# A change to a kernel

A Trainium2 kernel in raw Bass. Each change is traced through the code before it is run; then its result is given, and at the end why.

## The inputs

From the reference program:

~~~python
D_MODEL = 1024
BATCH = 1
SEQ = 1024
DEPTH = 1
D_MIX = D_MODEL
HEAD_DIM = 64
D_HYENA = D_MIX // 2
D_FOURIER = D_MIX - D_HYENA
N_HYENA_HEADS = D_HYENA // HEAD_DIM
N_FOURIER_GROUPS = D_FOURIER // HEAD_DIM
N_MIX_HEADS = N_HYENA_HEADS + N_FOURIER_GROUPS
D_IN_PROJ = 3 * D_HYENA + D_FOURIER
SHORT_CONV = 3
FILTER_EMB = 33
FILTER_BANDS = (FILTER_EMB - 1) // 2
FILTER_ORDER = 64
N_INNER_MLPS = 2
DECAY_FAST_PCT = 0.3
DECAY_SLOW_PCT = 1.5
DECAY_TARGET = 1e-2
N_GROUPS = 4
EXPERTS_PER_GROUP = 8
N_EXPERTS = N_GROUPS * EXPERTS_PER_GROUP
TOP_K = 2
D_EXPERT = D_MODEL // 2
MOE_BLOCK = 128
EPS = 1e-6
CHUNK = 64
BAND_CHUNKS = 9
ATTN_HEADS = 8
ATTN_WIDTH = ATTN_HEADS * HEAD_DIM
POOL_WINDOWS = (2, 4, 8, 16)
POOL_GROUPS = len(POOL_WINDOWS)
POOL_WIDTH = D_MODEL // 2
POOL_GROUP_DIM = POOL_WIDTH // POOL_GROUPS
MAX_REL_DIST = 256
N_REL = 2 * MAX_REL_DIST + 1
D_FF = 2816
CONV_WIDTH = 3
N_BRANCH = 2
_drawn_inputs = setup_inputs
def setup_inputs(seed=0):
    out = dict(first_inputs(seed))
    for name, value in second_inputs(seed + 1).items():
        if name != "x":
            out[name + "_2"] = value
    return out
def setup_inputs(seed=0):
    import zlib
    import numpy as np
    out = dict(_drawn_inputs(seed))
    spreads = {}
    factors = {'f_b_in': 3.695,
     'f_freq': 3.945,
     'b_group': 5.377,
     'b_router': 4.203,
     'b_gate_2': 8.0,
     'rel_bias_2': 6.346,
     'conv_b_2': 6.838}
    for name, (base, spread) in spreads.items():
        noise = np.random.default_rng([zlib.crc32(name.encode()), seed]).standard_normal(out[name].shape)
        drawn = base * np.exp(spread * noise) if base else spread * noise
        out[name] = jnp.asarray(drawn.astype(out[name].dtype))
    for name, factor in factors.items():
        out[name] = (out[name] * factor).astype(out[name].dtype)
    return out
~~~

## The kernel

This version passes the check below. Parts that the changes do not touch are left out, as marked.

~~~python
from contextlib import ExitStack, contextmanager
import numpy as np
import concourse.bass as bass
from concourse import mybir
ALU = mybir.AluOpType
ACT = mybir.ActivationFunctionType
AX_X = mybir.AxisListType.X
F32 = mybir.dt.float32
I32 = mybir.dt.int32
F32R = mybir.dt.float32r
P = 128
SEQ = 1024
D = 1024
TT = SEQ // P
# ... lines 15 to 19 left out
HEAD = 64
# ... lines 21 to 23 left out
F_ORDER = 64
HALF = SEQ // 2
JT = HALF // P
TWO_PI = 2.0 * np.pi
QUART = HALF // 2
GROUPS = 4
PER_GROUP = 8
EXPERTS = GROUPS * PER_GROUP
D_EXPERT = 512
CAP = 88
# ... lines 34 to 40 stand in the diff
RAW_SLOTS = OWN_SLOTS + TT * D // UNIT
SPLIT_SLOTS = 4
def _units():
# ... lines 44 to 49 left out
UNITS = _units()
# ... lines 51 to 60 left out
KEYS = BAND + CHUNK
KEY_TILES = KEYS // P
REL = 256
EXT = P + KEYS - 1
WINDOWS = (2, 4, 8, 16)
# ... lines 66 to 81 left out
def col(params, name, i, rows=P):
# ... lines 83 to 87 left out
        self.sem = sem
# ... lines 89 to 102 left out
class SplitRing:
# ... lines 104 to 113 left out
    def place(self, s, use):
        return (self.first_raw if isinstance(use, int) and use == 0 else self.raw)[s]
    def load(self, engine, s, use, source, first=False):
        if not first:
            engine.wait_ge(self.rest_done[s], use)
        engine.dma_start(self.place(s, use), source).then_inc(self.raw_in[s], 16)
    def high(self, act, s, use, first=False):
# ... lines 121 to 123 left out
        self.nc.scalar.activation(self.high_part[:, s], self.place(s, use), ACT.Copy).then_inc(self.high_done[s], 1)
    def rest(self, dve, s, use):
        dve.wait_ge(self.high_done[s], use + 1)
        self.nc.vector.tensor_tensor(self.rest_part[:, s], self.place(s, use), self.high_part[:, s].bitcast(F32), ALU.subtract) \
            .then_inc(self.rest_done[s], 1)
# ... lines 129 to 132 left out
class WideProduct:
    def __init__(self, nc, m, mem, name, xT, weight, raw, raw_in, ps):
        def sb(part, shape):
            return mem.enter_context(nc.sbuf_tensor(f"{name}_{part}", shape, F32R))
        self.nc, self.xT, self.weight, self.raw, self.ps = nc, xT, weight, raw, ps
# ... lines 138 to 145 left out
    def load(self, engine):
        for k in range(2, KT):
            engine.dma_start(self.raw[k], self.weight[k * P:(k + 1) * P, :]).then_inc(self.raw_in[k], 16)
# ... lines 149 to 164 left out
    def tile_product(self, pe, t, free, count, between=None):
        pe.wait_ge(self.x_rest, t + 1)
        if t >= 2:
            pe.wait_ge(free, count)
# ... lines 169 to 180 left out
def quarter_rows(A, n, a):
    rows = A["half_tables"][n, a * 2 * P:(a + 1) * 2 * P, 0:QUART]
# ... lines 183 to 211 left out
def project_first(nc, m, A, hT, filt):
    with ExitStack() as mem:
        sem = m.sem
# ... lines 215 to 220 left out
        weights = A["w_in"][0].rearrange("(k p) n -> p k n", p=P)
        ps = mem.enter_context(nc.psum_tensor("proj_ps", [P, PAIRS, 2, BANK], F32))
# ... lines 223 to 247 left out
        def _(sp):
# ... lines 249 to 270 left out
            for par in range(2):
                for phase in range(2):
                    at = 4 * par + 2 * phase
                    rows = A["decay"][par * HALF:(par + 1) * HALF, :].rearrange("(a p s) c -> p s a c", p=P, s=2)
                    sp.dma_start(filt.decay[:, at:at + 2, :], rows[:, phase, :, :]).then_inc(filt.decay_in, 16)
# ... lines 276 to 282 left out
        def _(pe):
# ... lines 284 to 311 left out
            def taps(n):
# ... lines 313 to 317 left out
                rows = slice(n % 2 * F_ORDER, (n % 2 + 1) * F_ORDER)
# ... lines 319 to 498 left out
def transform_mixes(nc, m, A, filt):
    with ExitStack() as mem:
        def sb(name, shape, dt=F32):
            return mem.enter_context(nc.sbuf_tensor(name, shape, dt))
        sem = m.sem
# ... lines 504 to 513 left out
        ps = mem.enter_context(nc.psum_tensor("mix_ps", [P, 8, BANK], F32))
# ... lines 515 to 577 left out
        def place(n):
# ... lines 579 to 738 left out
        def _(act):
# ... lines 740 to 768 left out
            for i in range(2):
                nc.scalar.activation(mids[:, i, :], ps[:, 4, 0:HT], ACT.Copy, scale=float((1 - 2 * i) / np.sqrt(SEQ * HEAD))).then_inc(mid_kept, 1)
# ... lines 771 to 820 left out
        def _(dve):
# ... lines 822 to 853 left out
            terms = znat[:].rearrange("p (q i) c -> p q i c", q=2)
# ... lines 855 to 889 left out
            def head_rstd(i):
                here = slice(i * QUART, (i + 1) * QUART)
                nc.vector.reciprocal(rstd[:, here], rstd[:, here]).then_inc(rstd_done, 1)
# ... lines 893 to 903 left out
def head_norm_route(nc, m, A):
    with ExitStack() as mem:
        def sb(name, shape, dt=F32):
            return mem.enter_context(nc.sbuf_tensor(name, shape, dt))
        sem = m.sem
        router = m.router
# ... lines 910 to 929 left out
        router.w = sb("router_w", [P, KT, P // 2])
# ... lines 931 to 952 left out
        logitT_kept = sem("logitT_kept")
        pick_done = sem("router_pick_done")
# ... lines 955 to 962 stand in the diff
            for t in range(TT):
                sp.dma_start(m.res[:, t, :], A["x"][0, t * P:(t + 1) * P, :]).then_inc(m.x_in, 16)
            router.load(sp, A)
            sp.dma_start(g_col[:], A["norm2_g"].rearrange("o (p k) -> p (o k)", p=P)).then_inc(g_col_in, 16)
            sp.wait_ge(w_rest_done, KT)
            sp.dma_start(g_row, A["norm2_g"].to_broadcast([P, D])).then_inc(g_in, 16)
            experts = ExpertSources(A)
            sp.dma_start(m.early_raw[:, 0, :], experts.source(*UNITS[0])).then_inc(m.expert_raw_in[0], 16)
            for t in range(TT):
                if t == TT - 2:
                    sp.wait_ge(x_rest_done, TT)
                    for i in range(1, 5):
                        place = m.early_raw[:, i, :]
                        sp.dma_start(place.rearrange("p (f n) -> p f n", n=D) if UNITS[i][1] >= 4 else place,
                                     experts.source(*UNITS[i])) \
                            .then_inc(m.expert_raw_in[i], 16)
# ... lines 979 to 987 stand in the diff
            pool.wait_ge(router.loaded, 112)
            pool.wait_ge(g_col_in, 16)
            nc.gpsimd.tensor_tensor(router.w[:, :, 0:NL], router.w[:, :, 0:NL],
                                    g_col[:].unsqueeze(2).to_broadcast([P, KT, NL]), ALU.mult).then_inc(router_scaled, 1)
        @block.tensor
        def _(pe):
# ... lines 994 to 1037 left out
            def logits_across(t):
# ... lines 1039 to 1044 left out
                H = P // 2
# ... lines 1046 to 1049 left out
            def logits(t):
# ... lines 1051 to 1056 left out
                nc.tensor.matmul(ps_l[:, t * NL:(t + 1) * NL], logitT[:], router_pick[:], start=True, stop=True) \
                    .then_inc(router.logit_mm, 1)
# ... lines 1059 to 1071 left out
        def _(act):
# ... lines 1073 to 1096 left out
            def keep_logits(t):
                act.wait_ge(logitT_mm, t + 1)
                if t:
                    act.wait_ge(router.logit_mm, t)
# ... lines 1101 to 1118 left out
        def _(dve):
# ... lines 1120 to 1140 left out
            def reciprocal_root(t):
                dve.wait_ge(tile_rms, t + 1)
                nc.vector.reciprocal(norm_rstd[:, t:t + 1], rms[:, t:t + 1]).then_inc(tile_rstd, 1)
                dve.wait_ge(tile_rstd, t + 1)
            def norm(t):
                if t < TT - 1:
                    reciprocal_root(t)
                if t >= 2:
                    dve.wait_ge(stored[t % 2], 16 * (t // 2))
# ... lines 1150 to 1160 left out
            nc.vector.reciprocal(rstd[:, BANK:SEQ], rstd[:, BANK:SEQ]).then_inc(rstd_done, 1)
# ... lines 1162 to 1169 left out
            def take_logits(t):
                dve.wait_ge(router.logit_mm, t + 1)
                nc.vector.scalar_tensor_tensor(out=router.logits[:, t, :], in0=ps_l[:, t * NL:(t + 1) * NL],
                                               scalar=norm_rstd[:, t:t + 1], in1=router.b[:], op0=ALU.mult,
# ... lines 1174 to 1177 left out
                t = TT - 1
                nc.vector.tensor_copy(hT[:, t % 2, :, :].rearrange("p (b k) c -> p b (k c)", b=2), ps_t[:]).then_inc(hT_done, 1)
# ... lines 1180 to 1185 stand in the diff
                if t + 2 < TT:
                    tile_rest(t + 2)
# ... lines 1188 to 1190 left out
                    take_logits(t - 1)
                norm(t)
            take_logits(TT - 1)
def first_mixer(nc, m, A):
    m.w_out_in = [m.sem(f"w_out_in{k}") for k in range(KT)]
    at = nc.sbuf_base + -nc.sbuf_base % 32 + ExpertWeights.FIRST[0] * UNIT * 4
    m.early_raw = nc.alloc_sbuf_tensor_at("expert_early_raw", [P, len(ExpertWeights.FIRST), UNIT], F32, offset=at)
    with nc.sbuf_tensor("K", [P, 2, 2, JT, BANK], F32) as m.K:
        with nc.sbuf_tensor("mixT", [P, KT, SEQ], F32) as m.mixT:
            at = nc.sbuf_base + -nc.sbuf_base % 32
            m.head_spread_r = nc.alloc_sbuf_tensor_at("head_spread_r", [NH, KT, P], F32R, offset=at)
            m.head_rstd = nc.alloc_sbuf_tensor_at("head_rstd", [NH, SEQ], F32, offset=at + SEQ * 4)
            m.head_rstd_high = nc.alloc_sbuf_tensor_at("head_rstd_high", [NH, SEQ], F32R, offset=at + 2 * SEQ * 4)
            m.head_rstd_rest = nc.alloc_sbuf_tensor_at("head_rstd_rest", [NH, SEQ], F32R, offset=at + 3 * SEQ * 4)
            with nc.sbuf_tensor("zT", [P, HT, SEQ], F32) as m.zT:
                with nc.sbuf_tensor("hT1_high", [P, KT, SEQ], F32R) as high, \
                        nc.sbuf_tensor("hT1_rest", [P, KT, SEQ], F32R) as rest, ExitStack() as mem:
                    filt = Filter(nc, m, mem)
                    project_first(nc, m, A, (high, rest), filt)
                transform_mixes(nc, m, A, filt)
            head_norm_route(nc, m, A)
class Router:
    def __init__(self, nc, m, mem):
        def sb(name, shape, dt=F32):
            return mem.enter_context(nc.sbuf_tensor(name, shape, dt))
        self.b = sb("router_b", [P, NL])
        self.before = sb("before", [P, P])
        self.idx = sb("index_row", [P, 2, EXPERTS])
# ... lines 1219 to 1224 stand in the diff
        self.blank = m.sem("router_w_blank")
    def load(self, sp, A):
        sp.wait_ge(self.blank, 1)
        sp.dma_start(self.w[:, :, 0:NL], A["w_router"].rearrange("(p k) n -> p k n", p=P)).then_inc(self.loaded, 16)
        sp.dma_start(self.b[:], A["b_router"].to_broadcast([P, NL])).then_inc(self.loaded, 16)
        sp.dma_start(self.before[:], A["before"]).then_inc(self.loaded, 16)
        sp.dma_start(self.idx[:], A["index_rows"].to_broadcast([P, 2, EXPERTS])).then_inc(self.loaded, 16)
        sp.dma_start(self.limits[:], A["limits"].to_broadcast([P, FULL_BLOCKS - 1])).then_inc(self.loaded, 16)
        sp.dma_start(self.count[:], A["count_row"].to_broadcast([P, CAP])).then_inc(self.loaded, 16)
        sp.dma_start(self.tokens[:], A["token_ids"]).then_inc(self.loaded, 16)
# ... lines 1235 to 1243 left out
class ExpertWeights(ExpertSources):
# ... lines 1245 to 1259 left out
    def place(self, s, i):
        place = self.raw[s]
        return place.rearrange("p (f n) -> p f n", n=D) if i >= 4 else place
    def load(self, engine, n):
        if n >= RAW_SLOTS:
            engine.wait_ge(self.rest_done, n - RAW_SLOTS + 1)
        e, i = UNITS[n]
        engine.dma_start(self.place(n % RAW_SLOTS, i), self.source(e, i)).then_inc(self.raw_in[n % RAW_SLOTS], 16)
    def high(self, act, n):
        act.wait_ge(self.raw_in[n % RAW_SLOTS], 16 * (n // RAW_SLOTS + 1))
        if n >= SPLIT_SLOTS:
            act.wait_ge(self.used, n - SPLIT_SLOTS + 1)
        self.nc.scalar.activation(self.high_part[:, n % SPLIT_SLOTS, :], self.raw[n % RAW_SLOTS], ACT.Copy) \
            .then_inc(self.high_done, 1)
    def rest(self, dve, n):
        dve.wait_ge(self.high_done, n + 1)
        s = n % SPLIT_SLOTS
        self.nc.vector.tensor_tensor(self.rest_part[:, s, :], self.raw[n % RAW_SLOTS],
                                     self.high_part[:, s, :].bitcast(F32), ALU.subtract).then_inc(self.rest_done, 1)
    def parts(self, s, at):
        return self.high_part[:, s, at:at + BANK], self.rest_part[:, s, at:at + BANK]
class CombinedRows:
# ... lines 1282 to 1284 left out
    def load(self, sp, t):
        sp.dma_start(self.m.res[:, t, :], self.m.mixed_dram[t * P:(t + 1) * P, :]).then_inc(self.tile_in[t], 16)
class Rows:
    SLOTS = 3
    def __init__(self, nc, m, mem):
        self.nc, self.m = nc, m
        self.data = mem.enter_context(nc.sbuf_tensor("rows", [CAP, self.SLOTS, D], F32))
        self.blank = m.sem("rows_blank")
        self.landed = [m.sem(f"rows_in{s}") for s in range(self.SLOTS)]
    def take(self, pool, s, ids):
        pool.indirect_dma_start(self.data[:, s, :], None, self.m.hn_dram, bass.IndirectOffsetOnAxis(ap=ids, axis=0),
                                bounds_check=SEQ - 1, oob_is_err=False).then_inc(self.landed[s], 16)
def route(nc, m, A, router, weights, rows):
    with ExitStack() as mem:
        def sb(name, shape, dt=F32):
            return mem.enter_context(nc.sbuf_tensor(name, shape, dt))
        sem = m.sem
        before, idx, limits, ps = router.before, router.idx, router.limits, router.ps
# ... lines 1303 to 1305 left out
        gexp = sb("gexp", [P, TT, GROUPS])
        gmask = sb("gmask", [P, TT, GROUPS])
        pg = sb("pg", [P, TT])
# ... lines 1309 to 1312 left out
        top = sb("top", [P, 2, TT])
        diff = sb("diff", [P, TT])
# ... lines 1315 to 1321 stand in the diff
        excl = sb("excl", [P, EXPERTS])
        r_of = sb("r_of", [P, 2, TT])
        e_of = sb("e_of", [P, 2, TT])
        s_of = sb("s_of", [P, 2, TT])
# ... lines 1326 to 1337 stand in the diff
        gdiff_done = sem("gdiff_done")
        gexp_done = sem("gexp_done")
# ... lines 1340 to 1345 stand in the diff
        weights_placed = sem("row_weights_placed")
        weight_mm = sem("row_weight_mm")
        ids_done = sem("row_ids_done")
        gather_begun = sem("first_gather_begun")
        steps = Steps(sem("route_steps"))
# ... lines 1351 to 1382 stand in the diff
        @block.scalar
        def _(act):
            act.wait_ge(gdiff_done, 1)
            nc.scalar.activation(gexp[:], gdiff[:], ACT.Exp).then_inc(gexp_done, 1)
            act.wait_ge(diff_done, 1)
            nc.scalar.activation(ratio[:], diff[:], ACT.Exp).then_inc(ratio_done, 1)
            for n in range(SPLIT_SLOTS - 1):
                weights.high(act, n)
        @block.vector
        def _(dve):
            def step(instruction):
                steps.end(instruction)
                steps.wait(dve)
            def wide(a, n):
                return a.unsqueeze(2).to_broadcast([P, TT, n])
            def over_tiles(a, n):
                return a.unsqueeze(1).to_broadcast([P, TT, n])
            def first_of(mask_out, values, largest, n):
# ... lines 1401 to 1403 left out
                step(nc.vector.tensor_reduce(first[:], c, AX_X, ALU.min))
                step(nc.vector.tensor_tensor(mask_out, over_tiles(idx[:, 0, 0:n], n), wide(first[:], n), ALU.is_equal))
            group = logits[:, :, 0:GROUPS]
# ... lines 1407 to 1417 stand in the diff
                                         logits[:, :, GROUPS:NL].rearrange("p t (g e) -> p t g e", g=GROUPS), in_group, ALU.mult))
            step(nc.vector.tensor_reduce(sel[:], both[:].rearrange("p t (g e) -> p t e g", g=GROUPS), AX_X, ALU.add))
            for slot in range(2):
                step(nc.vector.tensor_reduce(top[:, slot, :], sel[:], AX_X, ALU.max))
                first_of(hot[:, slot], sel[:], top[:, slot, :], PER_GROUP)
                if slot == 0:
                    step(nc.vector.scalar_tensor_tensor(out=sel[:], in0=hot[:, 0], scalar=NEG, in1=sel[:],
                                                        op0=ALU.mult, op1=ALU.add))
            nc.vector.tensor_tensor(diff[:], top[:, 1, :], top[:, 0, :], ALU.subtract).then_inc(diff_done, 1)
            for slot in range(2):
# ... lines 1428 to 1440 stand in the diff
                step(nc.vector.tensor_tensor(prod.rearrange("p s t e -> p (s t) e"), chosen, table, ALU.mult))
                step(nc.vector.tensor_reduce(out[:], prod, AX_X, ALU.add))
            picked(e_of, idx[:, 1, :].unsqueeze(1).to_broadcast(pairs + [EXPERTS]))
            dve.wait_ge(rank_mm, 1)
            step(nc.vector.tensor_copy(rank[:], ps[:, 1, 0:(TT + 1) * EXPERTS].rearrange("p (t e) -> p t e", t=TT + 1)))
            n_lim = FULL_BLOCKS - 1
            step(nc.vector.tensor_tensor(over, rank[:, TT, :].unsqueeze(2).to_broadcast([P, EXPERTS, n_lim]),
                                         limits[:].unsqueeze(1).to_broadcast([P, EXPERTS, n_lim]), ALU.is_gt))
            step(nc.vector.tensor_reduce(n_over[:], over, AX_X, ALU.add))
            step(nc.vector.tensor_tensor_scan(incl[:], m.ones[:, 0:EXPERTS], n_over[:], 0.0, ALU.mult, ALU.add))
# ... lines 1451 to 1458 left out
            step(nc.vector.tensor_tensor(blk[:], s_of[:], full[:], ALU.add))
            step(nc.vector.tensor_tensor(blk[:], blk[:], e_of[:], ALU.subtract))
            step(nc.vector.tensor_scalar(blk[:], blk[:], float(EXPERTS - 1), None, ALU.add))
            step(nc.vector.scalar_tensor_tensor(out=blk[:], in0=full[:], scalar=1.0, in1=blk[:], op0=ALU.min,
                                                op1=ALU.mult))
            step(nc.vector.tensor_tensor(blk[:], blk[:], e_of[:], ALU.add))
            step(nc.vector.scalar_tensor_tensor(out=r_of[:], in0=full[:], scalar=-float(CAP), in1=r_of[:],
                                                op0=ALU.mult, op1=ALU.add))
            nc.vector.tensor_tensor(at_row[:].rearrange("p s t c -> p (s t) c"),
# ... lines 1468 to 1504 stand in the diff
            return mem.enter_context(nc.sbuf_tensor(name, shape, dt))
        sem = m.sem
# ... lines 1507 to 1509 left out
        rows, rows_in = taken.data, taken.landed
        x_high = sb("x_high", [P, KT, CAP], F32R)
        x_rest = sb("x_rest", [P, KT, CAP], F32R)
        act_out = sb("gate_act", [CAP, D_EXPERT])
# ... lines 1514 to 1560 left out
        def silu(act):
            nc.scalar.activation(act_out[:], ps_gate[0:CAP, :], ACT.Silu).then_inc(act_done, 1)
        def multiply(dve):
            nc.vector.tensor_tensor(hid[:], act_out[:], ps_up[0:CAP, :], ALU.mult).then_inc(hid_done, 1)
        def x_high_part(act):
            nc.scalar.activation(x_high[:], ps_x[:, :, 0:CAP], ACT.Copy).then_inc(x_high_done, 1)
# ... lines 1567 to 1569 left out
        def hid_high_part(act):
            nc.scalar.activation(hid_high[:], ps_hid[:, :, 0:CAP], ACT.Copy).then_inc(hid_high_done, 1)
# ... lines 1572 to 1574 left out
        def left(act, s, w):
            nc.scalar.activation(y[:, s, 0:BANK], ps_y[0:CAP, 0, :], ACT.Copy, scale=w).then_inc(y_left, 1)
        def right(dve, s, w):
            nc.vector.tensor_scalar(y[:, s, BANK:D], ps_y[0:CAP, 1, :], w, None, ALU.mult).then_inc(y_right, 1)
# ... lines 1579 to 1584 left out
        def over_blocks(engine, count, body):
            with engine.If(count > 0):
                with engine.Fori(0, OVER) as j:
                    with engine.If(j < count):
# ... lines 1589 to 1595 stand in the diff
                sp.wait_ge(weights.rest_done, last_use + 1)
            def over(j):
                e = sp.value_load(m.over_table[0:1, bass.ds(j, 1)], min_val=0, max_val=EXPERTS - 1)
                sp.wait_ge(weights.rest_done, j * 6 + N_UNITS)
                for i in range(6):
# ... lines 1601 to 1605 left out
                    sp.dma_start(weights.place(i, i), source).then_inc(weights.raw_in[i], 16)
            count = over_count(sp)
            over_blocks(sp, count, over)
            sp.wait_ge(weights.rest_done, count * 6 + N_UNITS)
            sp.dma_start(m.final_row[:], A["final_g"].to_broadcast([P, D])).then_inc(m.final_in, 16)
            sp.wait_ge(y_out[1], 16 * (EXPERTS // 2))
            sp.wait_ge(y_out[0], (count + EXPERTS // 2) * 16)
# ... lines 1613 to 1619 left out
        def _(pool):
# ... lines 1621 to 1631 left out
            count = over_count(pool)
# ... lines 1633 to 1636 left out
            def over(j):
# ... lines 1638 to 1640 left out
                nc.gpsimd.tensor_copy(idx[:], m.row_ids[:, bass.ds(j + EXPERTS, 1)]).then_inc(over_idx, 1)
# ... lines 1642 to 1650 left out
        def _(pe):
# ... lines 1652 to 1656 left out
            def in_unit(b, i):
                n = in_at(b, i)
                pe.wait_ge(weights.rest_done, n + 1)
                in_products(pe, ps_gate if i < 2 else ps_up, n % SPLIT_SLOTS, i).then_inc(weights.used, 1)
# ... lines 1661 to 1670 left out
            def down(b):
# ... lines 1672 to 1675 left out
                for i in range(2):
                    n = out_at(b, i)
                    pe.wait_ge(weights.rest_done, n + 1)
                    out_products(pe, n % SPLIT_SLOTS, i).then_inc(weights.used, 1)
# ... lines 1680 to 1684 left out
            count = over_count(pe)
# ... lines 1686 to 1694 left out
            def over(j):
# ... lines 1696 to 1698 left out
                for i in range(4):
                    pe.wait_ge(weights.rest_done, j * 6 + (N_UNITS + i + 1))
                    in_products(pe, ps_gate if i < 2 else ps_up, i % SPLIT_SLOTS, i).then_inc(weights.used, 1)
# ... lines 1702 to 1704 left out
                for i in range(2):
                    pe.wait_ge(weights.rest_done, j * 6 + (N_UNITS + i + 5))
                    out_products(pe, (i + 4) % SPLIT_SLOTS, i).then_inc(weights.used, 1)
            over_blocks(pe, count, over)
        @block.scalar
        def _(act):
# ... lines 1711 to 1731 left out
            count = over_count(act)
# ... lines 1733 to 1750 left out
            def over(j):
                act.wait_ge(x_turned, j + (EXPERTS + 1))
                x_high_part(act)
                for i in range(6):
                    act.wait_ge(weights.raw_in[i], (j + (len(range(i, N_UNITS, RAW_SLOTS)) + 1)) * 16)
# ... lines 1756 to 1758 left out
                    act.wait_ge(weights.used, j * 6 + (N_UNITS + max(i - SPLIT_SLOTS + 1, 0)))
# ... lines 1760 to 1769 left out
        def _(dve):
# ... lines 1771 to 1787 left out
            def ahead(n):
                if n + SPLIT_SLOTS - 1 < len(UNITS):
# ... lines 1790 to 1796 stand in the diff
                    hid_in(b - 1)
                if b >= 2:
# ... lines 1799 to 1809 left out
            def over(j):
# ... lines 1811 to 1828 left out
def mixture(nc, m, A):
    with ExitStack() as mem:
        with ExitStack() as places:
            weights = ExpertWeights(nc, m, places, A)
            weights.add_parts(nc, places)
            rows = Rows(nc, m, places)
            m.row_ids = places.enter_context(nc.sbuf_tensor("row_ids", [CAP, BLOCKS], I32))
# ... lines 1836 to 1839 left out
def project_second(nc, m, A, hT):
    with ExitStack() as mem:
        sem = m.sem
# ... lines 1843 to 1872 left out
        place = m.res[:].rearrange("p t d -> p (t d)")
# ... lines 1874 to 1880 left out
        ps = mem.enter_context(nc.psum_tensor("qkvu_ps", [P, 4, 2, BANK], F32))
# ... lines 1882 to 1910 left out
        def _(sp):
# ... lines 1912 to 1921 left out
            for n in range(S, NW):
# ... lines 1923 to 1931 left out
                if n == S + 1:
                    sp.dma_start(m.bias_rows, A["rel_ext"].unsqueeze(1).to_broadcast([HEADS, P, EXT])).then_inc(m.bias_copied, 16)
            sp.wait_ge(m.bias_copied, 16)
            sp.wait_ge(pooled_done, HT)
            for h in range(HEADS):
                rows = bass.AP(tensor=m.bias_rows.tensor, offset=h * P * EXT + P - 1, ap=[[EXT - 1, P], [1, KEYS]])
                sp.dma_start(m.bias[:, h, :], rows).then_inc(bias_in, 16)
# ... lines 1939 to 2092 left out
        def _(dve):
            def inverse(n, t):
                dve.wait_ge(rms_done[n], t + 1)
                nc.vector.reciprocal(rstd[n][:, t:t + 1], rms[n][:, t:t + 1]).then_inc(rstd_done[n], 1)
# ... lines 2097 to 2116 left out
            nc.vector.tensor_copy(gamma_cols.rearrange("p (k c) -> p k c", k=KT),
                                  m.params[:, at:at + KT].unsqueeze(2).to_broadcast([P, KT, P])).then_inc(cols_done, 1)
# ... lines 2119 to 2157 left out
def band_attention(nc, m, A):
    with ExitStack() as mem:
        def sb(name, shape, dt=F32):
            return mem.enter_context(nc.sbuf_tensor(name, shape, dt))
        sem = m.sem
# ... lines 2163 to 2202 left out
        def _(pe):
            def scores(n):
# ... lines 2205 to 2209 left out
                for at in range(0, width, BANK):
                    n_keys = min(BANK, width - at)
                    for h in range(2):
                        rows = slice(HEAD * h, HEAD * (h + 1))
# ... lines 2214 to 2309 left out
def gated_mix(nc, m, A, hT):
    with ExitStack() as mem:
        def sb(name, shape, dt=F32):
            return mem.enter_context(nc.sbuf_tensor(name, shape, dt))
        sem = m.sem
        S = 2
        place = [m.res[:, i, :] for i in range(TT)]
# ... lines 2317 to 2458 left out
        def sb(part, shape):
            return mem.enter_context(nc.sbuf_tensor(f"{name}_{part}", shape, F32))
# ... lines 2461 to 2482 left out
    def vector_part(self, nc, dve, m, t, ps, res_in=None):
# ... lines 2484 to 2499 left out
def mix_output(nc, m, A, raw, blocks, up):
    with ExitStack() as mem:
        sem = m.sem
        norm = PostNorm(nc, m, mem, "mix_post", m.res)
        ps = mem.enter_context(nc.psum_tensor("w_o_ps", [P, 2, 2, BANK], F32))
# ... lines 2505 to 2569 left out
        def _(dve):
            H = KT // 2
# ... lines 2572 to 2613 left out
class TokenBlocks:
    ORDER = B11, B21, T2, T1, T3, T4, B22 = range(7)
    def __init__(self, nc, m, mem):
        self.nc, self.m = nc, m
        H = KT // 2
# ... lines 2619 to 2626 left out
    def place(self, given, plain, mixed):
        H = KT // 2
        if given in (self.T1, self.T2, self.T3):
            return mixed[:, (self.T1, self.T2, self.T3).index(given)]
        k, tokens = {self.B11: (0, 0), self.B21: (H, 0), self.T4: (0, BANK), self.B22: (H, BANK)}[given]
# ... lines 2632 to 2638 left out
    def rest(self, dve, given):
        dve.wait_ge(self.high_done, given + 1)
        self.nc.vector.tensor_tensor(self.rest_part(given), self.raw(given), self.high_part[:, given].bitcast(F32),
                                     ALU.subtract).then_inc(self.rest_done, 1)
    def parts(self, given, k):
        return self.high_part[:, given, k, :], self.rest_part(given)[:, k, :]
class UpWeights:
# ... lines 2646 to 2650 left out
    def load(self, sp, f):
        for s in range(2):
            at = s * D_FF + f * P
            for h in range(2):
                sp.dma_start(self.raw[:, f % 2, s, h], self.source[:, h, :, at:at + P]).then_inc(self.loaded[f % 2], 16)
def ffn_up(nc, m, A, blocks, up, pieces):
    with ExitStack() as mem:
        def sb(name, shape, dt=F32):
            return mem.enter_context(nc.sbuf_tensor(name, shape, dt))
        sem = m.sem
        H = KT // 2
# ... lines 2662 to 2676 left out
        ps = mem.enter_context(nc.psum_tensor("up_ps", [P, 8, BANK], F32))
# ... lines 2678 to 2687 left out
        prod = sem("ffn_prod")
        stored = [sem(f"ffn_prod_stored{i}") for i in range(2)]
# ... lines 2690 to 2710 left out
        def _(sp):
            def load(f):
                sp.wait_ge(rest_done, AT[f - 2, "P4"] + 1)
                sp.wait_ge(sums_done, 4 * (f - 1))
                up.load(sp, f)
# ... lines 2716 to 2728 left out
            for i in range(2):
                sp.wait_ge(stored[i], 16 * (FT // 2 - i))
# ... lines 2731 to 2768 left out
        def _(act):
# ... lines 2770 to 2785 left out
            def finish(f):
                joined_to(act, f, "value_late")
                if f >= 2:
                    act.wait_ge(stored[f % 2], 16 * (f // 2))
# ... lines 2790 to 2796 left out
            for n, (f, name) in enumerate(PLAN):
# ... lines 2798 to 2804 left out
                if name == "P3":
                    joined_to(act, f, "gate_early")
                    if f:
                        act.wait_ge(prod, f)
                    centre(f, 1, gate[:], gate_raw, gate_centre)
        @block.vector
        def _(dve):
            def rest(f, name):
                n = AT[f, name] + AHEAD
                if n < len(PLAN):
                    rest_of(n)
# ... lines 2816 to 2831 left out
            def gated(f):
                dve.wait_ge(gelu, f + 1)
                dve.wait_ge(value_far, f + 1)
                nc.vector.tensor_tensor(value[:, f % 2, :], value[:, f % 2, :], gate[:], ALU.mult).then_inc(prod, 1)
# ... lines 2836 to 2867 left out
class DownPieces:
# ... lines 2869 to 2875 left out
    def load(self, sp, n):
        f, s, half = n % FT, n % self.SLOTS, n // FT
        sp.dma_start(self.x_raw[s], self.m.prod_dram[f, :, half * BANK:(half + 1) * BANK]).then_inc(self.x_in[s], 16)
        sp.dma_start(self.w_raw[s], self.source[0, f * P:(f + 1) * P, :]).then_inc(self.w_in[s], 16)
def ffn_down(nc, m, A, pieces):
    with ExitStack() as mem:
        sem = m.sem
# ... lines 2883 to 2885 left out
        res = mem.enter_context(nc.sbuf_tensor("final_res", [P, TT, D], F32))
# ... lines 2887 to 2891 left out
        ps = mem.enter_context(nc.psum_tensor("down_ps", [P, QUAD, 2, BANK], F32))
# ... lines 2893 to 2895 left out
        stored = sem("stored")
# ... lines 2897 to 2906 left out
        def _(sp):
            for n in range(S, N):
# ... lines 2909 to 2916 left out
                if n == S:
                    sp.dma_start(norm.gamma[:], A["norm_ffn_post_2"].to_broadcast([P, D])).then_inc(norm.gamma_in, 16)
                    sp.dma_start(res[:], m.res_dram.rearrange("(t p) d -> p t d", p=P)).then_inc(norm.res_in, 16)
            for t in range(TT):
                sp.wait_ge(norm.added, t + 1)
                sp.dma_start(A["out"][0, t * P:(t + 1) * P, :], res[:, t, :]).then_inc(stored, 16)
            sp.wait_ge(stored, 16 * TT)
# ... lines 2924 to 3008 left out
def second_block(nc, m, A, section):
    m.res_dram = nc.dram_tensor("residual", (SEQ, D), F32).ap()
    m.prod_dram = nc.dram_tensor("gated_products", (FT, P, SEQ), F32).ap()
    m.bias_rows = nc.dram_tensor("bias_rows", (HEADS, P, EXT), F32).ap()
    with ExitStack() as mem:
        mem.enter_context(nc.sbuf_tensor("mixT2_room", [P, KT, SEQ], F32))
        m.mixT = m.mixT2
        with ExitStack() as mem2:
            def sb(name, shape, dt=F32):
                return mem2.enter_context(nc.sbuf_tensor(name, shape, dt))
# ... lines 3019 to 3025 left out
            with nc.sbuf_tensor("v", [P, TT, ATT], F32) as m.v:
                m.ring_high_at = nc.sbuf_base + -nc.sbuf_base % 32
                with nc.sbuf_tensor("qkvu_w_room", [P, 4, KT, P], F32):
# ... lines 3029 to 3060 left out
class Shared:
    def __init__(self, nc, ctx):
        def sb(name, shape, dt=F32):
            return ctx.enter_context(nc.sbuf_tensor(name, shape, dt))
        self.sem = nc.alloc_semaphore
        self.params = sb("params", [P, N_COLS])
        self.ident = sb("ident", [P, P])
        self.ones = sb("ones", [P, P])
# ... lines 3069 to 3071 left out
        self.res_at = nc.sbuf_base + -nc.sbuf_base % 32
# ... lines 3073 to 3076 left out
        self.bias_copied = self.sem("bias_copied")
        self.masked = self.sem("bias_masked")
        self.top_done = self.sem("top_done")
# ... lines 3080 to 3085 stand in the diff
        def sem(name):
            made.append(nc.alloc_semaphore(name))
            return made[-1]
        self.sem = sem
        yield
        self.sem = whole
        nc.clear_and_free_semaphores(made)
        nc.all_engine_barrier()
def _tables():
# ... lines 3095 to 3118 left out
    count = np.minimum(np.arange(max(WINDOWS))[None, :] + 1, np.array(WINDOWS)[:, None])
    edge = np.broadcast_to(np.array(WINDOWS)[:, None] / count, (P, len(WINDOWS), max(WINDOWS)))
    before = np.triu(np.ones((P, P)), 1)
# ... lines 3122 to 3164 left out
~~~

## The check

Each version is built for the chip and then run in the instruction-level simulator with its race detector on. The run must end, and the outputs must be finite and agree with the reference within bounds. A version can fail by a data race, a semaphore race, a deadlock, NaN or inf, wrong values, a read of memory that it has not written, or a refusal by the build. The simulator fills memory that was never written with NaN and refuses most reads of bytes that still belong to an earlier tile. The race detector takes semaphore waits and drains, with what follows from them, as order. Queue order serves between TensorE's matmuls and transposes, except in the row-tile case below; on another engine it does not order a compute instruction's write after an earlier compute instruction's read, whatever the distance. It also counts as data races, when nothing orders them, two engines on one PSUM bank and 32-partition quadrant, reads included; two matmuls from different row tiles of one tiling mode into one bank and quadrant; and two Pool instructions in which different Q7 cores both read or both write the same 16 partitions, the cores being counted from each operand's start partition. A wait on an engine's compute instruction covers its earlier compute instructions. Most reads of SBUF or PSUM bytes last written under another tensor's name are refused, padding included.

## Change 1, to the kernel above

~~~diff
--- before.py
+++ after.py
@@ -34,7 +34,7 @@
 OVER = 2 * SEQ // (CAP + 1)
 FULL_BLOCKS = (SEQ + CAP - 1) // CAP
 BLOCKS = EXPERTS + OVER
-NOWHERE = 4 * SEQ
+NOWHERE = SEQ
 NL = GROUPS + EXPERTS
 UNIT = 2 * D
 OWN_SLOTS = 9
@@ -955,8 +955,7 @@
         g_col_in = sem("norm2_g_col_in")
         router_scaled = sem("router_w_scaled")
         logit_out = sem("logits_out")
-        stored = [sem(f"norm2_stored{i}") for i in range(2)]
-        res_stored = sem("mixed_residual_stored")
+        stored, res_stored = m.norm2_stored, m.mixed_residual_stored
         block = mem.enter_context(nc.Block())
         @block.sync
         def _(sp):
@@ -979,9 +978,6 @@
                 sp.wait_ge(scaled_done, t + 1)
                 sp.dma_start(m.hn_dram[t * P:(t + 1) * P, :], scaled[:, t % 2, :]).then_inc(stored[t % 2], 16)
                 sp.dma_start(m.mixed_dram[t * P:(t + 1) * P, :], m.res[:, t, :]).then_inc(res_stored, 16)
-            for s in range(2):
-                sp.wait_ge(stored[s], 16 * TT // 2)
-            sp.wait_ge(res_stored, 16 * TT)
         @block.gpsimd
         def _(pool):
             nc.gpsimd.memset(router.w[:], 0.0).then_inc(router.blank, 1)
@@ -1180,6 +1176,8 @@
             for t in range(TT):
                 if t == 2:
                     dve.wait_ge(router.loaded, 112)
+                    for slot in range(2):
+                        nc.vector.tensor_scalar(router.place[:, slot, :], router.tokens[:], -float(NOWHERE), None, ALU.add)
                 add(t)
                 if t >= 2:
                     take_logits(t - 2)
@@ -1219,6 +1217,7 @@
         self.limits = sb("limits", [P, FULL_BLOCKS - 1])
         self.count = sb("count_row", [P, CAP])
         self.tokens = sb("token_ids", [P, TT])
+        self.place = sb("place", [P, 2, TT])
         self.logits = sb("logits", [P, TT, NL])
         self.loaded = m.sem("router_in")
         self.logit_mm = m.sem("logit_mm")
@@ -1315,7 +1314,9 @@
         ratio = sb("ratio", [P, TT])
         M = sb("M", [P, 2, TT, EXPERTS])
         both = sb("both", [P, TT, EXPERTS])
-        earlier = sb("earlier", [P, TT + 1, EXPERTS])
+        paired = sb("paired", [P, EXPERTS, TT + 1])
+        going_on = sb("going_on", [P, EXPERTS, TT + 1])
+        earlier = sb("earlier", [P, EXPERTS, TT + 1])
         rank = sb("rank", [P, TT + 1, EXPERTS])
         n_over = sb("n_over", [P, EXPERTS])
         incl = sb("incl", [P, EXPERTS])
@@ -1326,12 +1327,17 @@
         steps_in = sb("steps_in", [P, 2, TT, FULL_BLOCKS - 1])
         full = sb("full", [P, 2, TT])
         blk = sb("blk", [P, 2, TT])
-        at_row = sb("at_row", [P, 2, TT, CAP])
-        over = at_row[:].rearrange("p s t c -> p (s t c)")[:, 0:EXPERTS * (FULL_BLOCKS - 1)] \
-            .rearrange("p (e n) -> p e n", e=EXPERTS)
-        prod = at_row[:].rearrange("p s t c -> p (s t c)")[:, 0:2 * TT * EXPERTS].rearrange("p (s t e) -> p s t e", s=2, t=TT)
-        in_block = sb("in_block", [P, 2, TT, BLOCKS])
-        place = sb("place", [P, 2, TT])
+        terms = nc.alloc_sbuf_tensor_at("pair_terms", [P, 2 * TT * EXPERTS], F32, offset=nc.sbuf_base + -nc.sbuf_base % 32)
+        at_row = sb("at_row", [P, 2, TT, CAP], F32R)
+        at_row_bits = at_row[:].bitcast(F32)
+        over = terms[:, 0:EXPERTS * (FULL_BLOCKS - 1)].rearrange("p (e n) -> p e n", e=EXPERTS)
+        prod = terms[:].rearrange("p (s t e) -> p s t e", s=2, t=TT)
+        listed_blocks = BLOCKS + BLOCKS % 2
+        placed_w = nc.alloc_sbuf_tensor_at("placed_weights", [P, 2, TT, listed_blocks], F32,
+                                           offset=nc.sbuf_base + -nc.sbuf_base % 32)
+        in_block = sb("in_block", [P, 2, TT, listed_blocks], F32R)
+        in_block_bits = in_block[:].bitcast(F32)
+        place = router.place
         pair_w = sb("pair_w", [P, 2, TT])
         ends = sb("ends", [1, OVER, EXPERTS])
         over_f = sb("over_f", [1, OVER + 1])
@@ -1340,6 +1346,7 @@
         diff_done = sem("diff_done")
         ratio_done = sem("ratio_done")
         pairs_done = sem("pairs_done")
+        scan_ready = sem("scan_rows_ready")
         rank_mm = sem("rank_mm")
         places_done = sem("places_done")
         list_mm = sem("row_list_mm")
@@ -1351,32 +1358,43 @@
         block = mem.enter_context(nc.Block())
         @block.sync
         def _(sp):
+            for s in range(2):
+                sp.wait_ge(m.norm2_stored[s], 16 * TT // 2)
+            sp.wait_ge(m.mixed_residual_stored, 16 * TT)
             for n in range(len(weights.FIRST), RAW_SLOTS):
+                weights.load(sp, n)
+            sp.wait_ge(rows.landed[0], 16)
+            for n in range(RAW_SLOTS, RAW_SLOTS + 2):
                 weights.load(sp, n)
         @block.tensor
         def _(pe):
             pe.wait_ge(pairs_done, 1)
-            nc.tensor.matmul(ps[:, 1, 0:(TT + 1) * EXPERTS], m.ones[:], earlier[:].rearrange("p t e -> p (t e)"),
+            nc.tensor.matmul(ps[:, 1, 0:(TT + 1) * EXPERTS], m.ones[:], earlier[:].rearrange("p e t -> p t e"),
                              start=True, stop=False)
-            last = nc.tensor.matmul(ps[:, 1, 0:TT * EXPERTS], before[:], both[:].rearrange("p t e -> p (t e)"),
+            last = nc.tensor.matmul(ps[:, 1, 0:TT * EXPERTS], before[:], paired[:, :, 1:TT + 1].rearrange("p e t -> p t e"),
                                     start=False, stop=True)
             last.then_inc(rank_mm, 1)
             pe.wait_ge(places_done, 1)
             for slot in range(2):
                 for t in range(TT):
-                    last = nc.tensor.matmul(ps[0:CAP, 0, 0:BLOCKS], at_row[:, slot, t, :], in_block[:, slot, t, :],
+                    last = nc.tensor.matmul(ps[0:CAP, 0, 0:listed_blocks], at_row[:, slot, t, :], in_block[:, slot, t, :],
                                             start=(slot == 0 and t == 0), stop=(slot == 1 and t == TT - 1))
             last.then_inc(list_mm, 1)
             pe.wait_ge(weights_placed, 1)
             for slot in range(2):
                 for t in range(TT):
-                    last = nc.tensor.matmul(ps[0:CAP, 1, 0:BLOCKS], at_row[:, slot, t, :], in_block[:, slot, t, :],
+                    last = nc.tensor.matmul(ps[0:CAP, 1, 0:listed_blocks], at_row_bits[:, slot, t, :], placed_w[:, slot, t, :],
                                             start=(slot == 0 and t == 0), stop=(slot == 1 and t == TT - 1))
             last.then_inc(weight_mm, 1)
         @block.gpsimd
         def _(pool):
+            nc.gpsimd.memset(paired[:, :, 0:1], 0.0)
+            nc.gpsimd.memset(going_on[:, :, 0:1], 0.0)
+            nc.gpsimd.memset(going_on[:, :, 1:TT + 1], 1.0).then_inc(scan_ready, 1)
             nc.gpsimd.memset(rows.data[:], 0.0).then_inc(rows.blank, 1)
             pool.wait_ge(rows.blank, 1)
+            for s in range(2):
+                pool.wait_ge(m.norm2_stored[s], 16 * TT // 2)
             pool.wait_ge(ids_done, 1)
             rows.take(pool, 0, m.row_ids[:, 0:1])
             pool.sem_inc(gather_begun, 1)
@@ -1407,11 +1425,6 @@
             step(nc.vector.tensor_reduce(gmax[:], group, AX_X, ALU.max))
             nc.vector.tensor_tensor(gdiff[:], group, wide(gmax[:], GROUPS), ALU.subtract).then_inc(gdiff_done, 1)
             first_of(gmask[:], group, gmax[:], GROUPS)
-            for slot in range(2):
-                step(nc.vector.tensor_scalar(place[:, slot, :], router.tokens[:], -float(NOWHERE), None, ALU.add))
-            dve.wait_ge(gexp_done, 1)
-            step(nc.vector.tensor_reduce(pg[:], gexp[:], AX_X, ALU.add))
-            step(nc.vector.reciprocal(pg[:], pg[:]))
             all_groups = [P, TT, GROUPS, PER_GROUP]
             in_group = gmask[:].unsqueeze(3).to_broadcast(all_groups)
             step(nc.vector.tensor_tensor(both[:].rearrange("p t (g e) -> p t g e", g=GROUPS),
@@ -1428,13 +1441,10 @@
                 last = nc.vector.tensor_tensor(M[:, slot].rearrange("p t (g e) -> p t g e", g=GROUPS),
                                                hot[:, slot].unsqueeze(2).to_broadcast(all_groups), in_group, ALU.mult)
             step(last)
-            step(nc.vector.tensor_tensor(both[:], M[:, 0], M[:, 1], ALU.add))
-            step(nc.vector.memset(earlier[:, 0, :], 0.0))
-            for t in range(TT):
-                last = nc.vector.tensor_tensor(earlier[:, t + 1, :], earlier[:, t, :], both[:, t, :], ALU.add)
-                if t < TT - 1:
-                    step(last)
-            last.then_inc(pairs_done, 1)
+            dve.wait_ge(scan_ready, 1)
+            step(nc.vector.tensor_tensor(paired[:, :, 1:TT + 1].rearrange("p e t -> p t e"), M[:, 0], M[:, 1], ALU.add))
+            nc.vector.tensor_tensor_scan(earlier[:].rearrange("p e t -> p (e t)"), going_on[:].rearrange("p e t -> p (e t)"),
+                                         paired[:].rearrange("p e t -> p (e t)"), 0.0, ALU.mult, ALU.add).then_inc(pairs_done, 1)
             pairs = [P, 2 * TT]
             chosen = M[:].rearrange("p s t e -> p (s t) e")
             def picked(out, table):
@@ -1468,37 +1478,39 @@
                                     r_of[:].rearrange("p s t -> p (s t)").unsqueeze(2).to_broadcast(pairs + [CAP]),
                                     router.count[:].unsqueeze(1).to_broadcast(pairs + [CAP]), ALU.is_equal)
             step(nc.vector.tensor_tensor(in_block[:].rearrange("p s t c -> p (s t) c"),
-                                         blk[:].rearrange("p s t -> p (s t)").unsqueeze(2).to_broadcast(pairs + [BLOCKS]),
-                                         router.count[:, 0:BLOCKS].unsqueeze(1).to_broadcast(pairs + [BLOCKS]),
+                                         blk[:].rearrange("p s t -> p (s t)").unsqueeze(2).to_broadcast(pairs + [listed_blocks]),
+                                         router.count[:, 0:listed_blocks].unsqueeze(1).to_broadcast(pairs + [listed_blocks]),
                                          ALU.is_equal))
             nc.vector.tensor_tensor(in_block[:].rearrange("p s t c -> p (s t) c"),
-                                    in_block[:].rearrange("p s t c -> p (s t) c"),
-                                    place[:].rearrange("p s t -> p (s t)").unsqueeze(2).to_broadcast(pairs + [BLOCKS]),
+                                    in_block_bits.rearrange("p s t c -> p (s t) c"),
+                                    place[:].rearrange("p s t -> p (s t)").unsqueeze(2).to_broadcast(pairs + [listed_blocks]),
                                     ALU.mult).then_inc(places_done, 1)
+            dve.wait_ge(gexp_done, 1)
+            step(nc.vector.tensor_reduce(pg[:], gexp[:], AX_X, ALU.add))
+            step(nc.vector.reciprocal(pg[:], pg[:]))
             dve.wait_ge(ratio_done, 1)
             step(nc.vector.tensor_scalar(diff[:], ratio[:], 1.0, None, ALU.add))
             step(nc.vector.reciprocal(diff[:], diff[:]))
             step(nc.vector.tensor_tensor(pair_w[:, 0, :], diff[:], pg[:], ALU.mult))
             step(nc.vector.tensor_tensor(pair_w[:, 1, :], pair_w[:, 0, :], ratio[:], ALU.mult))
+            weights.rest(dve, 0)
+            dve.wait_ge(list_mm, 1)
+            listed = ps[0:CAP, 0, 0:BLOCKS]
+            nc.vector.tensor_scalar(m.row_ids[:], listed, float(NOWHERE), None, ALU.add).then_inc(ids_done, 1)
+            nc.vector.scalar_tensor_tensor(out=placed_w[:].rearrange("p s t c -> p (s t) c"),
+                                           in0=in_block_bits.rearrange("p s t c -> p (s t) c"), scalar=0.0,
+                                           in1=pair_w[:].rearrange("p s t -> p (s t)").unsqueeze(2).to_broadcast(pairs + [listed_blocks]),
+                                           op0=ALU.not_equal, op1=ALU.mult).then_inc(weights_placed, 1)
             step(nc.vector.tensor_tensor(ends[:], incl[0:1, :].unsqueeze(1).to_broadcast([1, OVER, EXPERTS]),
                                          idx[0:1, 1, 0:OVER].unsqueeze(2).to_broadcast([1, OVER, EXPERTS]), ALU.is_le))
             step(nc.vector.tensor_reduce(over_f[:, 0:OVER], ends[:], AX_X, ALU.add))
             step(nc.vector.tensor_scalar(over_f[:, 0:OVER], over_f[:, 0:OVER], float(EXPERTS - 1), None, ALU.min))
             step(nc.vector.tensor_copy(over_f[:, OVER:OVER + 1], incl[0:1, EXPERTS - 1:EXPERTS]))
             nc.vector.tensor_copy(m.over_table[:], over_f[:])
-            weights.rest(dve, 0)
-            dve.wait_ge(list_mm, 1)
-            listed = ps[0:CAP, 0, 0:BLOCKS]
-            nc.vector.tensor_scalar(m.row_ids[:], listed, float(NOWHERE), None, ALU.add).then_inc(ids_done, 1)
-            placed = in_block[:].rearrange("p s t c -> p (s t) c")
-            nc.vector.scalar_tensor_tensor(out=placed, in0=placed, scalar=0.0,
-                                           in1=pair_w[:].rearrange("p s t -> p (s t)").unsqueeze(2).to_broadcast(pairs + [BLOCKS]),
-                                           op0=ALU.not_equal, op1=ALU.mult).then_inc(weights_placed, 1)
+            dve.wait_ge(gather_begun, 1)
+            weights.rest(dve, 1)
             dve.wait_ge(weight_mm, 1)
             nc.vector.tensor_copy(m.row_w[:], ps[0:CAP, 1, 0:BLOCKS])
-            dve.wait_ge(gather_begun, 1)
-            for n in (1, 2):
-                weights.rest(dve, n)
 def experts(nc, m, A, weights, taken):
     with ExitStack() as mem:
         def sb(name, shape, dt=F32):
@@ -1589,7 +1601,7 @@
                         body(j)
         @block.sync
         def _(sp):
-            for n in range(RAW_SLOTS, len(UNITS)):
+            for n in range(RAW_SLOTS + 2, len(UNITS)):
                 weights.load(sp, n)
             for s in range(OWN_SLOTS, RAW_SLOTS):
                 last_use = max(range(s, N_UNITS, RAW_SLOTS))
@@ -1790,7 +1802,7 @@
                     weights.rest(dve, n + SPLIT_SLOTS - 1)
             count = over_count(dve)
             x_in(0)
-            for n in range(3, SPLIT_SLOTS - 1):
+            for n in range(2, SPLIT_SLOTS - 1):
                 weights.rest(dve, n)
             for b in range(EXPERTS + 1):
                 if b:
@@ -3080,6 +3092,8 @@
         self.x_in = self.sem("x_in")
         self.expert_raw_in = [self.sem(f"expert_raw_in{s}") for s in range(RAW_SLOTS)]
         self.consts_set = self.sem("consts_set")
+        self.norm2_stored = [self.sem(f"norm2_stored{i}") for i in range(2)]
+        self.mixed_residual_stored = self.sem("mixed_residual_stored")
     @contextmanager
     def section(self, nc):
         whole, made = self.sem, []
~~~

### Trace

1. Inventory, in diff order.
 - NOWHERE goes from 4096 to 1024.
 - `stored` and `res_stored` become Shared semaphores; the three closing SP waits of `head_norm_route` go.
 - DVE fills a new `router.place` at t == 2; its two writes leave `route`.
 - `earlier` becomes [P,32,9], with new `paired` and `going_on`.
 - `terms` is aliased under `at_row` (now F32R), and `placed_w` under `in_block` (F32R, 56 columns).
 - A new semaphore `scan_ready` appears.
 - SP in `route` waits for the stores, loads units to 12, waits `rows.landed[0]`, then loads 13 and 14.
 - The matmul operands change; Pool gains three memsets and two waits.
 - DVE is reordered: `pg` later, a scan in place of the eight-add loop, `rest(2)` moved to `experts`.

2. NOWHERE. The place value is token − 1024, from −1024 to −1, never zero, so `ALU.not_equal` with 0.0 still finds a chosen pair. A product 0 × negative gives −0.0, which compares equal to zero. Unlisted rows become 0 + 1024 = 1024, and `bounds_check=SEQ - 1` skips 1023 < 1024; those rows stay at the memset zero. Each listed row has one nonzero term, and integers up to 1024 in magnitude need at most 10 significant bits beyond the leading one.

3. `router.place`. Does anything write it before its read? At t == 2, after `dve.wait_ge(router.loaded, 112)`: seven loads of 16 give 112, the tokens load included. The two slots are written to separate halves. The first reader is the `in_block` product in `route`, on DVE, after many `step` waits on later DVE instructions, and such a wait covers earlier ones. Ordered.

4. The scan. `going_on` is 0 at t=0 and 1 for t=1..8; `paired` is 0 at t=0. With op0 mult and op1 add, state = going_on·state + paired. Expert 0: column 0 gives 0, column 1 gives both[0], column 8 gives the sum of tiles 0..7. Expert 1, column 0: 0·state + 0 resets. Expert 31 ends the 288 elements likewise. This equals the old `earlier`. M is finite, so 0·state makes no NaN.

5. Its ordering. The last memset increments `scan_ready`, and that wait covers the two before it. DVE writes columns 1..8 under `step`, then scans, then `pairs_done`; PE waits for it, so `paired` is covered too. PE reads `earlier[:].rearrange("p e t -> p t e")`: 9×32 = 288 columns in t-major order, matching `rank`. The second matmul covers 256 columns, 8×32. Both stay within 512. The moving AP is 3-D against a flat output; element counts agree. The Trainium skill does not forbid a strided moving operand in SBUF; dim 0 still steps one partition.

6. `terms` under `at_row`. `over` needs 32·11 = 352 of 512 elements (FULL_BLOCKS = 1111 // 88 = 12), and `prod` needs 2·8·32 = 512. Every printed write and read of `prod` and `over` is a `step`, before `at_row` is filled. `at_row` fills 16·88·4 = 5632 bytes under its own name, so the matmul reads no `terms` bytes. `at_row_bits` is a bitcast of the same tensor.

7. `placed_w` under `in_block`. OVER = 2048 // 89 = 23, BLOCKS = 55, listed 56. `router.count` has 88 columns, so 0:56 exists; column 55 matches no block and is zero. The write of `placed_w` reads `in_block_bits` and writes the same element positions, after `list_mm`, so PE has finished with `in_block`. Weight matmuls read `placed_w`, written in full under that name. F32R operands are both F32R in the list matmuls, both F32 in the weight ones.

8. PSUM. The list goes to bank 0. DVE reads `listed`; PE then writes bank 1 after `weights_placed`, while the earlier `rank` copy from bank 1 is a `step`. No shared bank is open.

9. Units. ACT makes highs 0, 1, 2. DVE does rest(0) before `list_mm`, and rest(1) after `gather_begun`. SP's loads 13 and 14 need rest_done ≥ 1 and 2, both reached inside `route`. `landed[0]` needs Pool's take, which needs `ids_done`, independent of rest(1). In `experts`, `x_in(0)` then rest(2), and SP starts at 15. No cycle. `gexp_done` is still waited for before `pg`; `ratio_done` precedes the rewrite of `diff`.

10. Removed waits. Each `stored` gets 4 stores, 64 = 16·8//2; `res_stored` gets 128. Shared semaphores are not among a section's cleared ones. The gather reads `hn_dram` after Pool's waits. Units 9..12 live in `m.res` (RAW_SLOTS = 9 + 4 = 13), and SP waits for `mixed_residual_stored` before loading units from 5 on. The DRAM and `m.res` hazards are closed.

11. The remaining question is `scaled`. DVE's `stored[t % 2], 16 * (t // 2)` proves only stores 0..5 landed, so stores 6 and 7 may still read `scaled` when `route` starts. A block end by itself does not show that these SP stores have landed. Before any wait on `norm2_stored`, ACT writes high slots 0..2, Pool writes `paired`, `going_on` and `rows.data`, and DVE writes `route` temporaries.
 Do these share bytes with `scaled`? K and mixT take 64 KiB; the nine own raw slots take 72 KiB. If `scaled` (8 KiB) lies in the raw slots, SP's new wait closes it. If it lies under the high parts, `rows` or the temporaries, it races. The allocation of `scaled` is left out, as are the high-part and temporary bases; the overlap cannot be established.

12. Space. `route` grows by about 2.4 KiB plus alignment; `router` grows by 64 bytes. No total can be formed.

13. Weighing. The arithmetic, the aliasing and the waits all close in printed lines. The riskiest new access is a late store of `scaled` running into `route`; SP's waits on `m.norm2_stored` ahead of its loads close the raw slots, and no printed line shows an overlap with the unguarded writers. The forecast is a pass; a data race on `scaled` is the main alternative.

Verdict before the run: it passes the check (chance of passing: 62 in 100).

### Result

The version passed the check. It also gave the right result on a Trainium2 chip.

## Why change 1 passed

A near version failed with a semaphore race:

~~~text
SemaphoreRace: Pool (I-3293) clears semaphore 132:norm2_stored0 from 64 to 0 but is not ordered after these increments of it, which may then land after it:
  SP (I-2355) (incremented it to 64)
~~~

From that version to this one:

~~~diff
--- before.py
+++ after.py
@@ -1192,6 +1192,4 @@
 def first_mixer(nc, m, A):
     m.w_out_in = [m.sem(f"w_out_in{k}") for k in range(KT)]
-    m.norm2_stored = [m.sem(f"norm2_stored{i}") for i in range(2)]
-    m.mixed_residual_stored = m.sem("mixed_residual_stored")
     at = nc.sbuf_base + -nc.sbuf_base % 32 + ExpertWeights.FIRST[0] * UNIT * 4
     m.early_raw = nc.alloc_sbuf_tensor_at("expert_early_raw", [P, len(ExpertWeights.FIRST), UNIT], F32, offset=at)
@@ -3095,4 +3093,6 @@
         self.expert_raw_in = [self.sem(f"expert_raw_in{s}") for s in range(RAW_SLOTS)]
         self.consts_set = self.sem("consts_set")
+        self.norm2_stored = [self.sem(f"norm2_stored{i}") for i in range(2)]
+        self.mixed_residual_stored = self.sem("mixed_residual_stored")
     @contextmanager
     def section(self, nc):
~~~

The change takes three waits off SP at the end of `head_norm_route`, so the stores that raise `norm2_stored` may still be running when that phase ends. The waits now stand in `route`, on SP and, for `norm2_stored`, on Pool. The semaphores therefore have to outlive the section that raises them.

`section` swaps `self.sem` for a version that appends to `made`, and ends with `nc.clear_and_free_semaphores(made)`. The printed version makes both names in `Shared.__init__`, where `self.sem = nc.alloc_semaphore`, so they never enter `made` and no section clears them.

The near version made them in `first_mixer` with `m.sem(...)`. Its message says that Pool "clears semaphore 132:norm2_stored0 from 64 to 0", unordered after the SP increment to 64. The value fits: four stores of 16 per semaphore. Likely a section around `first_mixer` ended before `route` waited; the lines that open the sections are left out. The rule comes from the message and the code: a clear must be ordered after every increment it could wipe out.

The gather stays ordered by Pool's `pool.wait_ge(m.norm2_stored[s], 16 * TT // 2)`, ahead of `rows.take`. SP's wait on `m.mixed_residual_stored` guards the raw loads placed in `m.res`.

The trace in hindsight. The forecast was right. Step 10 decided it: "Shared semaphores are not among a section's cleared ones" is exactly what separates this version from the near one, though the step does not say what a clear would have done.

One figure is false. Step 12: "`route` grows by about 2.4 KiB". `paired` and `going_on` add 1152 bytes each, `in_block` adds 64, and the moved `place` takes 64 away: 2304 bytes, 2.25 KiB, before alignment.

Step 11 rested on left-out allocations and kept open whether late stores of `scaled` meet writers in `route`. The pass settles that for the paths executed on these inputs, and the chip run gave the right result. Step 6 spoke only of the printed accesses to `prod` and `over`, and step 10 took `FIRST` to hold five units though its line is left out; neither raised a fault. Step 2's "those rows stay at the memset zero" is shown only for the first gather into a slot: `rows` has three slots for 55 blocks, and no printed line blanks a slot again, so a skipped row in a reused slot may hold an older row.

To carry over. When a wait on DMA stores moves from the phase that issues them to a later one, check where the semaphore is allocated: if a section clears it at its end, ahead of the moved wait, the semaphore must belong to a longer-lived owner; and wherever the clear stands, it must be ordered after the last increment.
